# A change to a kernel

A Trainium2 kernel in Tile. Each change is traced through the code before it is run; then its result is given, and at the end why.

## The inputs

From the reference program:

~~~python
D_MODEL = 1024
BATCH = 1
SEQ = 512
DEPTH = 1
HEAD_DIM = 64
N_BRANCHES = 4
BRANCH_WIDTH = D_MODEL // 4
A_HEADS = BRANCH_WIDTH // HEAD_DIM
A_PATTERNS = ((128, 1), (512, 4), (2048, 16))
A_BLOCK = 128
B_HEADS = BRANCH_WIDTH // HEAD_DIM
B_LATENT = D_MODEL // 16
IDX_HEADS = 8
IDX_DIM = 32
TOPK_MAX = 256
TOPK_DIV = 4
Q_BLOCK = 128
C_HEADS = 4
C_KEY_DIM = 32
C_VAL_DIM = BRANCH_WIDTH // C_HEADS
C_GATE_RANK = 16
C_GATE_TAU = 16.0
C_CHUNK = 64
D_HEADS = 4
D_HEAD_SIZE = BRANCH_WIDTH // D_HEADS
D_DECAY_RANK = 16
D_ICLR_RANK = 16
D_GATE_RANK = 32
D_GN_EPS = 64e-5
D_IN_WIDTH = 3 * BRANCH_WIDTH + D_DECAY_RANK + D_ICLR_RANK + D_GATE_RANK
RPB_BUCKETS = 32
RPB_MAX_DIST = 2048
RPB_HEADS = A_HEADS + B_HEADS
MOE_GROUPS = 4
MOE_PER_GROUP = 8
MOE_EXPERTS = MOE_GROUPS * MOE_PER_GROUP
MOE_TOPK = 2
MOE_HIDDEN = 256
DN_ALPHA = (2 * DEPTH) ** 0.25
DN_BETA = (8 * DEPTH) ** -0.25
LN_EPS = 1e-5
IN_WIDTH = sum(w for _, w in IN_SPLITS)
DEPTH_2 = 2
N_BRANCH = 5
def setup_inputs(seed=0):
    out = dict(first_inputs(seed))
    for name, value in second_inputs(seed + 1).items():
        if name != "x":
            out[name + "_2"] = value
    return out
def setup_inputs(seed=0):
    import zlib
    import numpy as np
    out = dict(_drawn_inputs(seed))
    spreads = {}
    factors = {'d_k_k': 63.464,
     'd_gn_b': 8.0,
     'router_g_bias': 3.477,
     'router_e_bias': 4.204,
     'conf_dw_b_2': 10.548,
     'conf_ln_b_2': 18.536,
     'attn_sink_2': 64.0,
     'mem_norm_2': 8.0,
     'hg_lb_logits_2': 7.68,
     'hg_onorm_2': 4.719,
     'conf_ln_g_2': 7.368,
     'rel_bias_2': 4.814}
    for name, (base, spread) in spreads.items():
        noise = np.random.default_rng([zlib.crc32(name.encode()), seed]).standard_normal(out[name].shape)
        drawn = base * np.exp(spread * noise) if base else spread * noise
        out[name] = jnp.asarray(drawn.astype(out[name].dtype))
    for name, factor in factors.items():
        out[name] = (out[name] * factor).astype(out[name].dtype)
    return out
~~~

## The kernel

This version passes the check below. Parts that the changes do not touch are left out, as marked.

~~~python
import math
from contextlib import ExitStack
import numpy as np
import concourse.bass as bass
import concourse.tile as tile
from concourse import mybir
from concourse._compat import with_exitstack
F32 = mybir.dt.float32
F16 = mybir.dt.float16
I32 = mybir.dt.int32
U32 = mybir.dt.uint32
AF = mybir.ActivationFunctionType
# ... lines 13 to 21 left out
RAWB, HLB = 2, 3
MR, MH = 6, 3
# ... lines 24 to 38 left out
def consts():
# ... lines 40 to 51 left out
    m1.append(np.concatenate([incl, strict], 1))
# ... lines 53 to 55 left out
    m1.append(same64 & incl)
# ... lines 57 to 91 left out
for _name, _w in (("mem", 8), ("dw", 62), ("dwb", 2), ("lng", 2), ("lnb", 2), ("sc", 6), ("on", 1), ("lb", 8)):
# ... lines 93 to 95 left out
def pack(inp):
# ... lines 97 to 118 left out
    def put(name, a):
        p[:a.shape[0], P1[name][0]:P1[name][0] + a.shape[1]] = a
# ... lines 121 to 158 left out
    wm = g("w_mem_kv_2")
    f["wm2"] = wm.reshape(2, 8, 128, 2, 256).transpose(0, 3, 2, 1, 4).reshape(2, 2, 128, 2048)
    f["mem"] = g("mem_2")[0].reshape(2, 128, 1024).transpose(1, 0, 2)
    p2 = np.zeros((2, 128, P2_W), np.float32)
    for l in range(2):
        def put2(name, a):
            p2[l, :, P2[name][0]:P2[name][1]] = a
        put2("mem", vec2(g("mem_norm_2")[l]))
# ... lines 167 to 171 left out
        put2("on", np.tile(g("hg_onorm_2")[l], 2)[:, None])
# ... lines 173 to 180 left out
class Kern:
    def __init__(self, ctx, tc, I, O, dbg):
        self.ctx, self.tc, self.I, self.O, self.dbg = ctx, tc, I, O, dbg
        nc = self.nc = tc.nc
        self.V, self.A, self.T, self.G, self.S = nc.vector, nc.scalar, nc.tensor, nc.gpsimd, nc.sync
        self.cp = ctx.enter_context(tc.tile_pool(name="cp", bufs=1))
        self.wp = ctx.enter_context(tc.tile_pool(name="wp", bufs=3))
        self.pm = ctx.enter_context(tc.tile_pool(name="pm", bufs=1, space=PSUM))
# ... lines 189 to 192 left out
    def gtile(self, name, tag, shape=(128, 512), dt=F32):
        self.uid += 1
        return self.pg.tile(list(shape), dt, name=f"{name}{self.uid}", tag=tag, bufs=self.GB[tag])
    def open_mid(self):
# ... lines 197 to 199 left out
        self.mr = self.mp_es.enter_context(self.tc.tile_pool(name="mr", bufs=1, reuse_waits="tile"))
        self.mp = self.mp_es.enter_context(self.tc.tile_pool(name="mp", bufs=1, reuse_waits="tile"))
    def sec(self, name):
        if self.dbg is not None and "_sec" in self.dbg:
            self.dbg["_sec"].append((self.nc.next_id(), name))
# ... lines 205 to 212 left out
        bufs = bufs or {"mm": 2, "mx": 2, "pd": 3, "o": 1}[tag]
        return self.pm.tile([128, 512], F32, tag=tag, name=f"{tag}{self.uid}", bufs=bufs)
    def unit(self, src, n=2048, pool=None, rb=None, hb=None, hpool=None, gp=None, rtag="raw"):
        self.uid += 1
        pool, hpool = pool or self.wp, hpool or self.wp
        raw = pool.tile([128, 2048], F32, tag=rtag, name=f"raw{self.uid}", bufs=rb or RAWB)
        self.S.dma_start(raw[:, :n], src)
        hi = hpool.tile([128, 2048], F16, tag="hi", name=f"hi{self.uid}", bufs=hb or HLB)
        lo = hpool.tile([128, 2048], F16, tag="lo", name=f"lo{self.uid}", bufs=hb or HLB)
        if gp:
            with self.tc.issue_after(gp["A"].ins):
                self.A.activation(hi[:, :n], raw[:, :n], AF.Copy, scale=WS)
                r = self.A.activation(raw[:, :n], raw[:, :n], AF.Copy, scale=WS)
            gp["A"] = r
            with self.tc.issue_after(gp["G"].ins):
                self.G.tensor_tensor(lo[:, :n], raw[:, :n], hi[:, :n], op=OP.subtract)
        else:
            self.A.activation(hi[:, :n], raw[:, :n], AF.Copy, scale=WS)
            self.V.scalar_tensor_tensor(lo[:, :n], raw[:, :n], WS, hi[:, :n], op0=OP.mult, op1=OP.subtract)
        return hi, lo
    def unit8(self, src, **kw):
        hi, lo = self.unit(src, **kw)
# ... lines 235 to 240 left out
    def pipeline(self, jobs, front, mid, back):
        prev = None
        for job in [*jobs, None]:
            s, t = [], []
            for hh in range(2):
                if job:
                    s.append(front(*job, hh))
                if prev:
                    t.append(mid(*prev[0], hh, prev[1][hh]))
# ... lines 250 to 261 left out
    def split(self, hi, lo, src, s):
        r = self.A.activation(hi, src, AF.Copy, scale=s)
        self.V.scalar_tensor_tensor(lo, src, s, hi, op0=OP.mult, op1=OP.subtract)
# ... lines 265 to 276 left out
def phase1(K):
    tc, nc, I = K.tc, K.nc, K.I
    V, A, T, G, S = K.V, K.A, K.T, K.G, K.S
# ... lines 280 to 283 left out
    TB = {"d": 12, "zl": 2, "M": 2, "mk": 2, "ds": 8, "X1": 6, "XX": 2, "Z": 2, "st": 2, "RA": 1,
          "pa": 6, "v": 1, "pb": 5, "s": 3, "pt": 2, "w": 4, "sm": 8, "m8": 2, "bias": 2}
    def big(name, shape, dt=F32):
        return pp.tile(list(shape), dt, name=name, tag=name, bufs=1)
    def tt(name, tag, shape=(128, 512), dt=F32):
        if tag in K.GB:
            return K.gtile(name, tag, shape, dt)
        K.uid += 1
        return pp.tile(list(shape), dt, name=f"{name}{K.uid}", tag=tag, bufs=TB[tag])
    v3 = lambda t: t.rearrange("p (c t) -> p c t", t=128)
    c8 = lambda t: t.rearrange("p (c t) -> p c t", t=64)
    def evac(q, dst, s=SC, eng="A"):
        if eng == "A":
            A.activation(dst, q, AF.Copy, scale=s)
# ... lines 298 to 301 left out
    w0 = [K.wp.tile([128, 2048], F16, tag=t, name=f"w0{t}", bufs=HLB) for t in ("hi", "lo")]
    w0r = K.wp.tile([128, 2048], F32, tag="raw", name="w0r", bufs=RAWB)
    x0r = K.wp.tile([128, 2048], F32, tag="raw", name="x0r", bufs=RAWB)
# ... lines 305 to 330 left out
    P = lambda n, a=0, b=None: p1[:, P1[n][0] + a:(P1[n][1] if b is None else P1[n][0] + b)]
# ... lines 332 to 352 left out
        q = K.ps("mm")
# ... lines 354 to 356 left out
        q = K.ps("mm")
# ... lines 358 to 363 left out
    def shift(q, mcol, name, tag):
        z = tt(name, tag)
        A.activation(z, q, AF.Copy, scale=ms[:, 7 + mcol:8 + mcol])
# ... lines 367 to 374 left out
        if K.dbg and name in K.dbg:
# ... lines 376 to 379 left out
    def proj_d0():
        qs = [K.ps("mm") for _ in range(2)]
        for k in range(8):
            for j, q in enumerate(qs):
                for i, (a, b) in enumerate(((0, 0), (0, 1), (1, 0))):
# ... lines 385 to 390 left out
        A.activation(ik, q, AF.Copy, scale=SC * XS)
# ... lines 392 to 402 left out
    def mixer_d(j):
# ... lines 404 to 410 left out
        A.activation(lw, q, AF.Tanh, scale=0.5, bias=hp[:, j:j + 1])
# ... lines 412 to 421 left out
        A.activation(rn, rn, AF.Exp, scale=-0.5)
        V.tensor_tensor(kk, kk, rn, op=OP.mult)
# ... lines 424 to 426 left out
        A.activation(a, q, AF.Tanh, scale=0.5, bias=hp[:, 2 + j:3 + j])
        V.tensor_scalar(a, a, 0.5, 0.5, op0=OP.mult, op1=OP.add)
# ... lines 429 to 436 left out
        V.tensor_tensor(ea, c, lw, op=OP.subtract)
        A.activation(ea, ea, AF.Exp)
        A.activation(en, c, AF.Exp, scale=-1.0)
# ... lines 440 to 443 left out
        V.tensor_tensor(B, kk, a, op=OP.mult)
        V.tensor_tensor(B, B, en, op=OP.mult)
# ... lines 446 to 450 left out
        V.tensor_tensor(kp, kp, k, op=OP.mult)
        Kh = en
        V.tensor_tensor(Kh, kp, en, op=OP.mult)
# ... lines 454 to 464 left out
        bc = lambda t: t[:, None, :].to_broadcast([t.shape[0], 4, 64])
# ... lines 466 to 470 left out
        for h in range(2):
# ... lines 472 to 480 left out
            M.append(m)
# ... lines 482 to 486 left out
            Xm.append(v4(tt("X", "X1", (128, 256))))
            XT.append(v4(tt("XT", "X1", (128, 256))))
# ... lines 489 to 497 left out
        def kv_part(h):
            b = slice(64 * h, 64 * h + 64)
            qz = K.ps("pd")
            for cc in range(4):
                q = K.ps("pd")
                T.matmul(q[:, 0:256], v3(Kh)[b, cc], RA[b, cc].rearrange("p a t -> p (a t)"), start=True, stop=True)
                mk = tt("mk", "mk", (128, 256))
                V.tensor_tensor(mk, q[:, 0:256], dmask, op=OP.mult)
                T.matmul(qz[:, 256 + 64 * cc:320 + 64 * cc], mk[:, 0:128], VT[:, cc, b], start=True, stop=True)
                T.matmul(qz[:, 64 * cc:64 * cc + 64], mk[:, 128:256], VT[:, cc, b], start=True, stop=True)
            Z.append(tt("Z", "Z", (128, 256)))
# ... lines 509 to 526 left out
        for l in range(1, 6):
            Pm = []
            for h in range(2):
                q = K.ps("pd")
                blocks(q, lambda i, f: M[h][f, i, 128 + f.start:128 + f.stop], Xm[h])
                Pm.append(v4(tt("Pm", "X1", (128, 256))))
# ... lines 533 to 541 left out
        for h in range(2):
            x = tt("XF", "XX")
            XF.append(x)
            G.memset(v3(x)[64:128, :, 0:64], 0.0)
            for f in half:
                A.activation(v3(x)[f, :, f], XT[h][f], AF.Copy)
# ... lines 548 to 572 left out
        for cc in range(4):
            U = v3(U0)[:, cc]
            if state is not None:
# ... lines 576 to 578 left out
            if cc < 3:
# ... lines 580 to 583 left out
                if state is None:
# ... lines 585 to 589 left out
            if state is not None:
                T.matmul(q[:, 0:128], RA[:, cc, 0], state, start=True, stop=False)
            for h in range(2):
                b = slice(64 * h, 64 * h + 64)
                T.matmul(q[:, b], M[h][:, cc, 0:128], U[:, b], start=state is None and h == 0, stop=h == 1)
# ... lines 595 to 603 left out
        A.activation(ys, Y, AF.Square, scale=0.125)
# ... lines 605 to 608 left out
        V.tensor_tensor(Y3, Y3, rb(0), op=OP.mult)
        V.tensor_tensor(y8(ys), VT.rearrange("p c (h d) -> p (c h) d", d=64), b8(bon), op=OP.mult)
        V.tensor_tensor(v3(ys), v3(ys), rb(256), op=OP.add)
        V.tensor_tensor(Y, Y, ys, op=OP.add)
# ... lines 613 to 619 left out
        V.tensor_tensor(ys, q, g, op=OP.mult)
        out_y(3, j, ys, f"yd{j}")
    skew = K.dp.tile([8, 128, 640], F32, name="skew")
    def rel_tables():
        tmp = K.wp.tile([128, 2048], F32, tag="raw", name="reltmp", bufs=RAWB)
# ... lines 625 to 633 left out
    def bias_tile(h):
        t = tt("bias", "bias")
        src = skew[h]
        S.dma_start(t, bass.AP(tensor=src.tensor, offset=src.offset + 127, ap=[[639, 128], [1, 512]]))
        return t
    def attend(q_of, k_of, v_of, bias_h, extra, fin):
        st = {}
        def front(j, i, h):
# ... lines 642 to 651 left out
            if extra[i] is not None:
# ... lines 653 to 675 left out
        K.pipeline([(j, i) for j in range(2) for i in range(4)], front, mid, back)
    def qs_of(w, name, tag):
        out = []
        for j in range(2):
            q = ctile(w, j)
            for h in range(2):
                out.append(tt(name, tag, (128, 2, 512), F16))
                K.stack_q(out[-1], q, h, SC * XS)
        return out
    def proj_a():
# ... lines 686 to 688 left out
        for j in range(2):
            q = ctile(w, j)
            t, z = tt("ak", "pa", (128, 2, 512), F16), tt("akz", "s", (128, 512), F16)
            for h in range(2):
                K.stack_k(t[:, h], z, q, h, SC * XS)
                ks.append(t[:, h])
# ... lines 695 to 703 left out
    def mem_rms():
        t = K.wp.tile([128, 2048], F32, tag="raw", name="memraw", bufs=RAWB)
        S.dma_start(t, I["mem"].rearrange("p a n -> p (a n)"))
        for a in range(2):
            junk = tt("junk", "gt", (128, 1024), F16)
            A.activation(junk, t[:, 1024 * a:1024 * a + 1024], AF.Square, scale=1.0 / 32, accum_out=K.memr[:, a:a + 1])
        K.rstd(K.memr, K.memr, 1e-6)
    Bm = {}
    iqd = K.dp.tile([2, 128, 2, 512], F16, name="iqd")
    def proj_b():
        w = K.unit8(I["w1"][4])
        Bm["iq"] = []
        for j in range(2):
# ... lines 717 to 720 left out
            for hh in range(2):
# ... lines 722 to 724 left out
                Bm["iq"].append(t)
        hi, lo = K.unit(I["w1s"], 576)
# ... lines 727 to 744 left out
        A.activation(kc, q, AF.Copy, scale=XS)
# ... lines 746 to 748 left out
    def index_b():
        ck, iq, ik = Bm["ck"], Bm["iq"], D["ik"]
        neg = Bm["neg"] = [None]
        for i in range(1, 4):
# ... lines 753 to 767 left out
            for _ in range(16):
# ... lines 769 to 772 left out
            neg.append(acc)
# ... lines 774 to 786 left out
    def proj_c():
# ... lines 788 to 796 left out
        for j in range(2):
# ... lines 798 to 801 left out
            og.append(t)
# ... lines 803 to 810 left out
        A.activation(e, e, AF.Exp, scale=-1.0)
        A.activation(e, e, AF.Ln, bias=1.0)
        V.scalar_tensor_tensor(z, z, 0.0, e, op0=OP.min, op1=OP.subtract)
        cum = e
        V.tensor_tensor_scan(cum, rst[:, 0], z, 0.0, op0=OP.mult, op1=OP.add)
        A.activation(z, cum, AF.Exp, scale=1.0 / 16)
# ... lines 817 to 819 left out
        V.tensor_tensor(cq, cq, z, op=OP.mult)
        A.activation(z, cum, AF.Exp, scale=-1.0 / 16)
        V.tensor_tensor(z, z, ck, op=OP.mult)
# ... lines 823 to 825 left out
        A.activation(kd, kd, AF.Exp, scale=1.0 / 16)
        V.tensor_tensor(kd, kd, ck, op=OP.mult)
# ... lines 828 to 874 left out
    def merge(n):
        hi, lo = K.unit(I["wb1"][n])
        wb = (hi.rearrange("p (k n) -> p k n", k=2), lo.rearrange("p (k n) -> p k n", k=2))
        for u in range(4):
            w = K.unit8(I["w1"][12 + 4 * n + u])
            for j in range(2):
                mt = 2 * u + j
# ... lines 882 to 884 left out
                q = K.ps("mm" if n == 0 else "pd")
                K.mm3(q, wb, slice(128 * mt, 128 * mt + 128), (yh[n], yl[n]), slice(0, 512), 2)
                if merged[mt] is None:
                    merged[mt] = tt("mg", "mg")
                    V.scalar_tensor_tensor(merged[mt], g, 1.0, q, op0=OP.add, op1=OP.mult)
                else:
                    V.scalar_tensor_tensor(g, g, 1.0, q, op0=OP.add, op1=OP.mult)
                    G.tensor_tensor(merged[mt], merged[mt], g, op=OP.add)
    def step(name, f, *a, hi=0):
        K.sec(name)
        if hi:
            with tc.high_priority(offset=hi):
# ... lines 897 to 903 left out
    step("memr", mem_rms)
# ... lines 905 to 918 left out
    K.sec("out1")
    mh, ml = [K.mp.tile([128, 8, 512], F16, tag="xe", name=n, bufs=2) for n in ("mh", "ml")]
    for mt in range(8):
        K.split(mh[:, mt], ml[:, mt], merged[mt], 0.5 / WS)
        if K.dbg and "merged" in K.dbg:
            t = tt("dbg", "gt")
            V.tensor_scalar(t, merged[mt], 0.5 / (WS * YS), None, op0=OP.mult)
            K.dump_at("merged", t, mt)
# ... lines 927 to 932 left out
def layer_out(K, ws, x, fin, late=None):
    qs = {}
    late = late or (lambda m: None)
    for m, half in ((0, 0), (1, 0), (0, 1), (1, 1), (2, 0), (2, 1), (3, 0), (3, 1)):
        q = qs[m, half] = K.ps("pd" if half else "mm")
        for i in range(2):
            K.mm3(q[:, 256 * i:256 * i + 256], ws[2 * half + i], slice(0, 256), x, slice(128 * m, 128 * m + 128), 8,
# ... lines 940 to 946 left out
    V = K.V
# ... lines 948 to 951 left out
def ln_apply(K, z, sm, g, b, eng=None):
    V = K.V
    if eng is None:
# ... lines 955 to 958 left out
    K.A.activation(z, z, AF.Identity, scale=sm[:, 14:15], bias=sm[:, 15:16])
    V.tensor_tensor(z, z, g, op=OP.mult)
    eng.tensor_tensor(z, z, b, op=OP.add)
def to_chan(K, hl, m, src, diag=None):
    for d in range(0, 8, 4):
        q = K.ps()
        for i in range(4):
            o, x = q[:, 128 * i:128 * i + 128], src[:, 128 * (d + i):128 * (d + i) + 128]
            if diag is None:
# ... lines 968 to 973 left out
def ln_params(K, i, ts):
    src = K.I["ln1"].rearrange("o (g i n) -> o g i n", g=2, i=2)
    for g, t in enumerate(ts):
        K.S.dma_start(t, src[:, g, i].to_broadcast([128, 1024]))
    return ts
def moe(K):
    ctx, tc, nc, I = K.ctx, K.tc, K.nc, K.I
    V, A, T, G, S = K.V, K.A, K.T, K.G, K.S
    xres, mp = K.xres, K.mp
    SC = 1.0 / (WS * XS)
    def big(name, shape, dt=F32, tag=None, bufs=1):
        K.uid += 1
        return mp.tile(list(shape), dt, name=f"{name}{K.uid}", tag=tag or name, bufs=bufs)
    K.sec("router")
    us = big("us", [128, 128], F16)
    S.dma_start(us, I["us"])
    on = big("on", [128, 128], F16)
# ... lines 991 to 1001 left out
    xth = [K.gtile("xth", "mg", (128, 1024), F16) for _ in range(4)]
    xtl = [K.gtile("xtl", "mg", (128, 1024), F16) for _ in range(4)]
# ... lines 1004 to 1006 left out
    K.sec("out1")
    ws = [K.unit8(I["wo1"][u], hpool=mp if u == 0 else None, hb=MH if u == 0 else None) for u in range(4)]
    lnp = ln_params(K, 0, [K.gtile("lnp", "yy", (128, 1024)) for _ in range(2)])
# ... lines 1010 to 1012 left out
    def fin(m, qs):
        x = xres[:, m]
        for i, q in enumerate(qs):
# ... lines 1016 to 1020 left out
    def late(m):
        x = xres[:, m]
        xc = [K.gtile("xc", "gt", (128, 8, 128), F16) for _ in range(2)]
# ... lines 1024 to 1028 left out
        A.activation(x, x, AF.Copy, scale=ALPHA)
    layer_out(K, ws, K.cur, fin, late)
    K.sec("router")
# ... lines 1032 to 1044 left out
    V.tensor_tensor(t4, i4(4), b4(gf, 4), op=OP.is_equal)
# ... lines 1046 to 1062 left out
    V.tensor_tensor(ohs, oh[0], oh[1], op=OP.add)
    q = K.ps()
    for m in range(4):
        for mm in range(m):
            T.matmul(q[:, 32 * m:32 * m + 32], on, ohs[:, mm], start=mm == 0, stop=False)
        T.matmul(q[:, 32 * m:32 * m + 32], us, ohs[:, m], start=m == 0, stop=True)
    for mm in range(4):
# ... lines 1070 to 1074 left out
        V.tensor_tensor(lw, oh[k], rk, op=OP.mult)
# ... lines 1076 to 1086 left out
    def gather(OH, xe, cs):
        n = cs.stop - cs.start
        nd = 512 // n
        for d in range(0, 8, nd):
            for a, xt in enumerate((xth, xtl)):
# ... lines 1092 to 1097 left out
                if a == 0:
                    A.activation(dst, src, AF.Copy)
# ... lines 1100 to 1107 left out
    V.tensor_scalar(idx, sl, 2047.0, None, op0=OP.min)
# ... lines 1109 to 1112 left out
    V.tensor_reduce(pt, t5, axis=AX.X, op=OP.add)
# ... lines 1114 to 1122 left out
    K.sec("moe")
# ... lines 1124 to 1126 left out
    def munit(src):
# ... lines 1128 to 1130 left out
        if 0 <= e < 2:
            raw = dict(pool=K.ap, rb=1, rtag=("ah", "al")[e])
        else:
            r = (i + 2 if e < 0 else i) % (MR + RAWB)
            raw = dict(pool=K.mr, rb=MR) if r < MR else dict(pool=K.wp, rb=RAWB)
        part = dict(hpool=K.wp, hb=HLB) if i % (MH + HLB) < HLB else dict(hpool=mp, hb=MH)
        return K.unit(src, gp=marks if i in GP else None, **raw, **part)
    def up(e0, pr, xe):
        q = K.ps("mm")
        for s in range(2):
            w = [r3(munit(I["mgu"][e0 + i, s]), 8) for i in range(2)]
            for k in range(8):
                for n, (a, b) in enumerate(((0, 0), (0, 1), (1, 0))):
# ... lines 1144 to 1152 left out
    def down(e0, h):
# ... lines 1154 to 1160 left out
        for half in range(2):
            hs = slice(512 * half, 512 * half + 512)
            q = K.ps("pd")
            for k in range(2):
                for n, (a, b) in enumerate(((0, 0), (0, 1), (1, 0))):
# ... lines 1166 to 1168 left out
            A.activation(ye[:, hs], q, AF.Copy, scale=1.0 / (WS * YS))
# ... lines 1170 to 1187 left out
    K.moe_out = ysl, idx, wt
def moe_dense(K, mp, over, oh, wt, xt):
    tc, nc, I = K.tc, K.nc, K.I
    V, A, T, G, S = K.V, K.A, K.T, K.G, K.S
# ... lines 1192 to 1195 left out
    gmd = K.dp.tile([32, 128, 4], F32, name="gmd")
    g2 = lambda k: oh[k].rearrange("p m e -> p e m")
    w2 = lambda k: wt[:, k][:, None, :].to_broadcast([128, 32, 4])
    V.tensor_tensor(gm, g2(0), w2(0), op=OP.mult)
    V.tensor_tensor(gt, g2(1), w2(1), op=OP.mult)
    V.tensor_tensor(gm, gm, gt, op=OP.add)
    S.dma_start(gmd.rearrange("e p m -> p e m"), gm)
    tile8 = lambda name, dt: mp.tile([128, 8192 // mybir.dt.size(dt)], dt, name=name, tag="xe", bufs=2)
    def unit(src, name):
        raw = tile8(f"{name}r", F32)
        S.dma_start(raw, src)
        hl = tile8(f"{name}s", F16)
        K.split(hl[:, 0:2048], hl[:, 2048:4096], raw, WS)
        return hl[:, 0:2048], hl[:, 2048:4096]
    rv = nc.values_load(over[0:1, 0:1], min_val=0, max_val=512)
    with tc.If(rv > 64):
        V.memset(wt, 0.0)
        i16 = mp.tile([128, 128], F16, name="i16")
        V.tensor_copy(i16, K.ident)
        xc = K.act()
        for a in range(2):
            for k in range(8):
                q = K.ps()
                for m in range(4):
                    T.matmul(q[:, 128 * m:128 * m + 128], xt[a][m][:, 128 * k:128 * k + 128], i16, start=True, stop=True)
                A.activation(xc[a][:, k], q, AF.Copy)
        with tc.For_i(0, 32, 1) as e:
            gc = mp.tile([128, 4], F32, name="dgc")
            S.dma_start(gc, gmd[bass.ds(e, 1)].rearrange("e p m -> p (e m)"))
            V.tensor_scalar(gc, gc, 1.0 / (WS * YS), None, op0=OP.mult)
            qs = []
            for s in range(2):
                w = unit(I["mgu"][bass.ds(e, 1), s].rearrange("e p n -> p (e n)"), f"dgu{s}")
                w = tuple(t.rearrange("p (k n) -> p k n", k=8) for t in w)
                for j in range(2):
                    q = K.ps("pd" if s else "mx")
                    K.mm3(q, w, slice(128 * j, 128 * j + 128), xc, slice(0, 512), 8)
                    qs.append(q)
            t = K.gtile("dh", "yy", (128, 2, 2, 512), F16)
            hh, hl = t[:, 0], t[:, 1]
            for j in range(2):
                h = K.gtile("dh", "gt")
                A.activation(h, qs[j], AF.Tanh, scale=0.5 * SC)
                V.scalar_tensor_tensor(h, h, 1.0, qs[j], op0=OP.add, op1=OP.mult)
                V.scalar_tensor_tensor(h, h, 0.5 * SC * SC, qs[2 + j], op0=OP.mult, op1=OP.mult)
                K.split(hh[:, j], hl[:, j], h, YS)
            wd = unit(I["mdn"][bass.ds(e, 1)].rearrange("e p n -> p (e n)"), "ddn")
            wd = tuple(t.rearrange("p (k n) -> p k n", k=2) for t in wd)
            for m in range(4):
                for half in range(2):
                    hs = slice(512 * half, 512 * half + 512)
                    q = K.ps("pd")
                    K.mm3(q, wd, hs, (hh, hl), slice(128 * m, 128 * m + 128), 2, stat_w=False)
                    V.scalar_tensor_tensor(xres[:, m, hs], q, gc[:, m:m + 1], xres[:, m, hs], op0=OP.mult, op1=OP.add)
def phase2(K):
    tc, nc, I = K.tc, K.nc, K.I
    V, A, T, G, S = K.V, K.A, K.T, K.G, K.S
    pc = K.ctx.enter_context(tc.tile_pool(name="pc", bufs=1, reuse_waits="tile"))
    cur = [pc]
    ident, bones = K.ident, K.bones
    xres = K.xres
    SC = 1.0 / (WS * XS)
    def big(name, shape, dt=F32, tag=None, bufs=1, pool=None):
        K.uid += 1
        return (pool or cur[0]).tile(list(shape), dt, name=f"{name}{K.uid}", tag=tag or name, bufs=bufs)
    TB = {"hp": 8, "hw": 10, "hs": 4, "s4": 6, "c": 6, "ct": 2, "up": 3, "yh": 3, "yl": 3, "y0": 2, "gt": 3, "mg": 4, "sm": 12,
          "os": 4, "os2": 4}
    KE = G
    def tt(name, tag, shape=(128, 512), dt=F32):
        return big(name, shape, dt, tag, TB[tag])
    v3 = lambda t: t.rearrange("p (c t) -> p c t", t=128)
    c8 = lambda t: t.rearrange("p (c t) -> p c t", t=64)
    K.sec("p2init")
    rst = big("rst", [128, 512], F16)
    V.memset(rst, 1.0)
    V.memset(c8(rst)[:, :, 0:1], 0.0)
    onesf = big("onesf", [128, 128])
    V.memset(onesf, 1.0)
    def evac(q, dst, s=SC, eng="A"):
        if eng == "A":
# ... lines 1276 to 1299 stand in the diff
            S.dma_start(w, I["wm2"][l, u].rearrange("p (k n) -> p k n", k=8))
            q = K.ps("mm")
            for a in range(2):
                c = slice(128 * a, 128 * a + 128)
                for k in range(8):
                    m = mT[k // 2][:, k % 2]
# ... lines 1306 to 1316 stand in the diff
            out.append(t)
        return out
    prm, kvs = [], []
    for l in range(2):
        t = big("p2t", [128, P2_W], tag=f"p2t{l}")
        S.dma_start(t, I["p2"][l])
        d = {n: t[:, a:b] for n, (a, b) in P2.items()}
        x = big("p2x", [128, 128], tag=f"p2x{l}")
        V.tensor_scalar(x[:, 8:16], d["mem"], XS, None, op0=OP.mult)
        d["memx"] = x[:, 8:16]
        V.tensor_scalar(x[:, 16:78], d["dw"], 0.5 * SC, None, op0=OP.mult)
        d["dwx"] = x[:, 16:78]
        V.tensor_scalar(x[:, 78:79], d["on"], 0.5 * SC, None, op0=OP.mult)
        d["onx"] = x[:, 78:79]
        if l == 1:
            lb = d["lb"]
            mx, e0, e1, li = x[:, 80:84], x[:, 84:88], x[:, 88:92], x[:, 92:96]
            V.tensor_tensor(mx, lb[:, 0:4], lb[:, 4:8], op=OP.max)
            V.tensor_tensor(e0, lb[:, 0:4], mx, op=OP.subtract)
            V.tensor_tensor(e1, lb[:, 4:8], mx, op=OP.subtract)
            A.activation(x[:, 84:92], x[:, 84:92], AF.Exp)
            V.tensor_tensor(e0, e0, e1, op=OP.add)
            V.reciprocal(e0, e0)
            V.tensor_tensor(e1, e1, e0, op=OP.mult)
            V.tensor_scalar(li, e1, -1.0, 1.0, op0=OP.mult, op1=OP.add)
            d["lb1"], d["lb1i"] = e1, li
        d["sink"] = big("sink", [128, 8], tag=f"sink{l}")
        S.dma_start(d["sink"][:, 0:4], I["sink"][l].to_broadcast([128, 4]))
        V.tensor_scalar(d["sink"][:, 4:8], d["sink"][:, 0:4], -1.0, None, op0=OP.mult)
        prm.append(d)
    def row(src):
        K.uid += 1
        t = cur[0].tile([128, 1024], F32, name=f"row{K.uid}", tag="row", bufs=2)
        S.dma_start(t, src.to_broadcast([128, 1024]))
        return t
    def pre_norm(l, m, hl, pre):
        x = xres[:, m]
        s = tt("pns", "os2", (128, 4))
        junk = tt("junk", "gt", (128, 1024), F16)
        A.activation(junk, x, AF.Square, scale=1.0 / 32, accum_out=s[:, 0:1])
        K.rstd(s[:, 1:2], s[:, 0:1], 1e-6)
        hn = big("hn", [128, 1024], tag="mg", bufs=TB["mg"] if l else 2)
        if l:
            V.scalar_tensor_tensor(hn, x, s[:, 1:2], pre, op0=OP.mult, op1=OP.mult)
            to_chan(K, hl, m, hn)
        else:
            G.tensor_tensor(hn, x, pre, op=OP.mult)
            d = big("dr", [128, 128], tag="dr", bufs=2)
            A.activation(d, ident, AF.Copy, scale=s[:, 1:2])
            to_chan(K, hl, m, hn, d)
    skew = K.dp.tile([4, 128, 512], F32, name="skew2")
    def rel_tables():
        tmp = K.wp.tile([128, 2048], F32, tag="raw", name="reltmp2", bufs=RAWB)
        oh, radd, rel = tmp[0:32, 0:512], tmp[0:4, 512:1024], tmp[0:4, 1024:1536]
        S.dma_start(oh, I["oh"][:, 640:1152])
        S.dma_start(radd, I["rel_add2"])
        S.dma_start(tmp[0:32, 1536:1540], I["rel2"])
        q = K.ps()
        T.matmul(q[0:4], tmp[0:32, 1536:1540], oh, start=True, stop=True)
        V.tensor_tensor(rel, q[0:4], radd, op=OP.add)
        S.dma_start(skew, rel[:, None, :].to_broadcast([4, 128, 512]))
    def combine(ygs, lnp, pre):
        ysl, idx, wt = K.moe_out
        X = K.act()
        def gather(m):
            for k in range(2):
                G.indirect_dma_start(out=ygs[m, k], out_offset=None, in_=ysl,
                                     in_offset=bass.IndirectOffsetOnAxis(ap=idx[:, k, m:m + 1], axis=0))
        sms = [tt("lns", "os", (128, 16)) for _ in range(4)]
        def stats(m):
            x = xres[:, m]
            for k in range(2):
                V.scalar_tensor_tensor(x, ygs[m, k], wt[:, k, m:m + 1], x, op0=OP.mult, op1=OP.add)
            s = sms[m]
            junk = tt("junk", "gt", (128, 1024), F16)
            A.activation(junk, x, AF.Copy, scale=-1.0 / 1024, accum_out=s[:, 0:1])
            A.activation(junk, x, AF.Square, bias=s[:, 0:1], accum_out=s[:, 1:2])
            V.tensor_scalar(s[:, 12:13], s[:, 0:1], -1.0, None, op0=OP.mult)
            V.tensor_scalar(s[:, 13:14], s[:, 1:2], 1.0 / 1024, None, op0=OP.mult)
            K.rstd(s[:, 14:15], s[:, 13:14], 1e-5)
        def apply(m):
            ln_apply(K, xres[:, m], sms[m], lnp[:, 0], lnp[:, 1], None)
            K.dump_at("x2", xres[:, m], m)
        def pre_n(m):
            pre_norm(0, m, X, pre)
        for m in range(4):
            gather(m)
        for f, m in ((stats, 0), (apply, 0), (stats, 1), (pre_n, 0), (apply, 1), (stats, 2), (pre_n, 1), (apply, 2),
                     (stats, 3), (pre_n, 2), (apply, 3), (pre_n, 3)):
            f(m)
        return X
    with (tc.tile_pool(name="cb", bufs=1, side="right", reuse_waits="tile") as cb,
          tc.tile_pool(name="mk", bufs=1, reuse_waits="tile") as mk,
          tc.tile_pool(name="mc", bufs=1, reuse_waits="tile") as mc):
        cur[0] = mc
        lnp = mk.tile([128, 2, 1024], F32, name="lnp")
        pre = mk.tile([128, 1024], F32, name="pre0")
        ygs = {(m, k): cb.tile([128, 1024], F32, name=f"yg{m}{k}") for m in range(4) for k in range(2)}
        K.sec("combine")
        def spread(dst, src):
            S.dma_start(dst[0:1], src)
            for i in range(0, dst.shape[1], 512):
                q = K.ps("pd")
                T.matmul(q, onesf[0:1], dst[0:1, i:i + 512], start=True, stop=True)
                A.activation(dst[:, i:i + 512], q, AF.Copy)
        ln = I["ln1"].rearrange("o (g i n) -> o g i n", g=2, i=2)
        for g in range(2):
            spread(lnp[:, g], ln[:, g, 1])
        spread(pre, I["pre"][0])
# ... lines 1426 to 1434 stand in the diff
    def layer(l, X):
        p2 = prm[l]
        W = I["w2"]
        def ctile(w, j):
            q = K.ps("mm")
            K.mm3(q, w, slice(128 * j, 128 * j + 128), X, slice(0, 512), 8)
            return q
        ready = {}
        def unit(u):
            return ready.pop(u, None) or K.unit8(W[l, u])
        def ahead(*us):
            for u in us:
                ready[u] = K.unit8(W[l, u])
        def csbuf(u, name, tag, s=SC):
            w = unit(u)
            out = []
            for j in range(2):
                t = tt(name, tag)
                evac(ctile(w, j), t, s)
                out.append(t)
            return out
        def silu_tile(q, name, tag):
            t = tt(name, tag)
            A.activation(t, q, AF.Tanh, scale=0.5 * SC)
            V.scalar_tensor_tensor(t, t, 1.0, q, op0=OP.add, op1=OP.mult)
            return t
        def silu2(u, name, tag):
            w = unit(u)
            return [silu_tile(ctile(w, j), name, tag) for j in range(2)]
        yh, yl = {}, {}
        def ytile(n):
            yh[n] = tt("yh", "yh" if n else "y0", shape=(128, 2, 512), dt=F16)
            yl[n] = tt("yl", "yl" if n else "y0", shape=(128, 2, 512), dt=F16)
        def out_y(n, j, src, s):
            K.split(yh[n][:, j], yl[n][:, j], src, s * YS)
            if K.dbg and f"y{l}_{n}_{j}" in K.dbg:
                t = tt("dbg", "gt")
                V.tensor_scalar(t, src, s, None, op0=OP.mult)
                K.dump(f"y{l}_{n}_{j}", t)
        H = {}
        def proj_h(j):
            w = unit(3 * j)
            if j == 0:
                qs = [K.ps("mm"), K.ps("mm")]
                for t in (slice(0, 384), slice(384, 512)):
                    for i in range(2):
                        K.mm3(qs[i][:, t], w, slice(128 * i, 128 * i + 128), X, t, 8)
            for d in (1, 0):
                q = ctile(w, 1 - d) if j else qs[1 - d]
                g, t = tt("hg", "hp"), tt("hf", "hp")
                V.tensor_scalar(g, q, SC, -80.0, op0=OP.mult, op1=OP.max)
                A.activation(g, g, AF.Exp, scale=-1.0)
                A.activation(g, g, AF.Ln, bias=1.0)
                A.activation(t, g, AF.Exp, scale=-1.0)
                if l == 0:
                    V.tensor_scalar(g, g, -1.0, None, op0=OP.mult)
                else:
                    c = 2 * d + j
                    V.tensor_scalar(t, t, p2["lb1i"][:, c:c + 1], p2["lb1"][:, c:c + 1], op0=OP.mult, op1=OP.add)
                    A.activation(g, t, AF.Ln)
                V.tensor_scalar(t, t, -1.0, 1.0, op0=OP.mult, op1=OP.add)
                H["g", d], H["k", d] = g, t
            w = unit(1 + 3 * j)
            H["q"] = tt("hq", "hp")
            evac(ctile(w, 0), H["q"])
            H["z"] = silu_tile(ctile(w, 1), "hz", "hp")
            if j == 0:
                w = unit(2)
                iT = H["i"] = big("iT", [128, 4, 256])
                for m in range(4):
                    q = K.ps("mm")
                    K.mm3(q[:, 0:256], w, slice(0, 256), X, slice(128 * m, 128 * m + 128), 8, stat_w=False)
                    evac(q[:, 0:256], iT[:, m])
        def mixer_h(j):
            if j == 0:
                ytile(0)
            kf, kb, gf, gb, qq, sz, iT = H["k", 0], H["k", 1], H["g", 0], H["g", 1], H["q"], H["z"], H["i"]
            a, e = gf, tt("he", "hw")
            V.tensor_tensor_scan(a, rst, gf, 0.0, op0=OP.mult, op1=OP.add)
            G.memset(e[:, 0:1], 0.0)
            V.tensor_tensor_scan(e[:, 1:512], gb[:, 0:511], rst[:, 1:512], 0.0, op0=OP.add, op1=OP.mult)
            sm = tt("hs", "hs", shape=(128, 2, 8))
            V.tensor_copy(sm[:, 0], c8(a)[:, :, 63])
            V.tensor_tensor(sm[:, 1], c8(e)[:, :, 63], c8(gb)[:, :, 63], op=OP.add)
            dec = tt("hd", "hs", shape=(128, 2, 8))
            A.activation(dec, sm, AF.Exp)
            sc = tt("sc", "hw").rearrange("p (h c t) -> p h c t", h=2, t=64)
            KK = tt("KK", "hw")
# ... lines 1523 to 1532 left out
            for h, q in enumerate(scores(KK, qq)):
                V.tensor_tensor(sc[:, h], q, m24(6), op=OP.mult)
            for lv in range(6):
                hw = 1 << lv
                nb = 512 // (2 * hw)
                hv = lambda t: t.rearrange("p (n two h) -> p n two h", two=2, h=hw)
                QQ, KK = tt("QQ", "hw"), tt("KK", "hw")
                am = hv(a)[:, :, 0, hw - 1:hw].to_broadcast([128, nb, hw])
                em = hv(e)[:, :, 1, 0:1].to_broadcast([128, nb, hw])
# ... lines 1542 to 1550 left out
                for h, q in enumerate(scores(KK, QQ)):
                    V.copy_predicated(sc[:, h], m24(lv).bitcast(I32), q)
            y, ss = tt("hy", "hw"), tt("hss", "hw")
# ... lines 1554 to 1564 left out
            KF, KB = tt("KF", "hw"), tt("KB", "hw")
# ... lines 1566 to 1570 left out
            QF, QB = tt("QF", "hw"), tt("QB", "hw")
# ... lines 1572 to 1577 left out
            for d, kk in enumerate((KF, KB)):
# ... lines 1579 to 1590 left out
                st = tt("hS", "hw")
                s8 = c8(st)
                order = list(range(8)) if d == 0 else list(range(7, -1, -1))
# ... lines 1594 to 1596 left out
                SS.append(s8)
            o = K.ps("pd")
            for c in range(8):
                parts = [(SS[0], QF)] * (c > 0) + [(SS[1], QB)] * (c < 7)
                for i, (S2, Q2) in enumerate(parts):
# ... lines 1602 to 1615 left out
        def proj_conf():
# ... lines 1617 to 1619 left out
            for j in range(2):
                q = ctile(w, j)
                t = tt("cb", "ct")
                A.activation(t, q, AF.Tanh, scale=0.5 * SC)
                u = tt("cu", "up", shape=(128, 544))
# ... lines 1625 to 1627 left out
                us.append(u)
            Cf["z"] = silu2(7, "cz", "c")
        def conformer():
            ytile(1)
            cs = []
            for j in range(2):
# ... lines 1634 to 1640 left out
                cs.append(c)
# ... lines 1642 to 1664 left out
        def shortconv():
# ... lines 1666 to 1669 left out
            for j in range(2):
                q = ctile(w, j)
                u = tt("su", "up", shape=(128, 544))
# ... lines 1673 to 1680 left out
                cs.append(c)
# ... lines 1682 to 1689 left out
        def proj_win():
# ... lines 1691 to 1699 left out
            z = tt("akz", "hw", (128, 512), F16)
# ... lines 1701 to 1705 left out
                q = K.ps("mm")
# ... lines 1707 to 1709 left out
        def window():
# ... lines 1711 to 1713 left out
            def front(j, i, hh):
                h = 2 * j + hh
                if i == 0:
                    bt = st["b", hh] = tt("wb", "hw")
                    src = skew[h]
                    S.dma_start(bt[:, 0:384], bass.AP(tensor=src.tensor, offset=src.offset + 127, ap=[[511, 128], [1, 384]]))
# ... lines 1720 to 1727 left out
                s = tt("s", "hw")[:, 0:nk]
                V.scalar_tensor_tensor(s, q[:, 0:nk], 0.125 / (XS * XS), bt[:, x0:x0 + nk], op0=OP.mult, op1=OP.add)
                sm = tt("sm", "sm", shape=(128, 4))
# ... lines 1731 to 1738 left out
            def mid(j, i, hh, s):
# ... lines 1740 to 1743 left out
                pt = tt("pt", "hw")
# ... lines 1745 to 1762 left out
        def proj_mem():
            w = unit(15)
            Mm["q"] = []
            for j in range(2):
                q = ctile(w, j)
                for hh in range(2):
                    t = tt("mq", "s4", (128, 2, 512), F16)
                    K.stack_q(t, q, hh, SC * XS)
                    Mm["q"].append(t)
            Mm["z"] = silu2(16, "mz", "s4")
        def memattn():
            ytile(4)
            mq, sz = Mm["q"], Mm["z"]
            kt, vt = kvs[l]
            MS = 0.125 / (XS * XS)
            st = {}
            def front(j, i2, hh):
# ... lines 1780 to 1785 left out
                sm = tt("sm", "sm", shape=(128, 6))
                V.tensor_reduce(sm[:, 0:2], q.rearrange("p (a n) -> p a n", a=2), axis=AX.X, op=OP.max)
                V.tensor_scalar(sm[:, 0:2], sm[:, 0:2], -MS, None, op0=OP.mult)
                s = tt("s", "hw")
# ... lines 1790 to 1797 left out
            def mid(j, i2, hh, s):
# ... lines 1799 to 1802 left out
                pt = tt("pt", "hw")
# ... lines 1804 to 1819 left out
        def merge(n):
            hi, lo = K.unit(I["wb2"][l, n])
            wb = (hi.rearrange("p (k n) -> p k n", k=2), lo.rearrange("p (k n) -> p k n", k=2))
            for u in range(4):
                w = K.unit8(I["wg2"][l, n, u])
                for j in range(2):
                    mt = 2 * u + j
                    q = ctile(w, j)
                    g = tt("g", "gt")
                    A.activation(g, q, AF.Tanh, scale=0.5 * SC)
                    q = K.ps("mx" if n == 2 else "pd")
                    K.mm3(q, wb, slice(128 * mt, 128 * mt + 128), (yh[n], yl[n]), slice(0, 512), 2)
                    if merged[mt] is None:
                        if j == 0:
                            mg = tt("mg", "mg", (128, 1024))
                        merged[mt] = mg[:, 512 * j:512 * j + 512]
                        V.scalar_tensor_tensor(merged[mt], g, 1.0, q, op0=OP.add, op1=OP.mult)
                    else:
                        V.scalar_tensor_tensor(g, g, 1.0, q, op0=OP.add, op1=OP.mult)
                        G.tensor_tensor(merged[mt], merged[mt], g, op=OP.add)
        def step(name, f, *a, hi=0):
            K.sec(f"{name}{l}")
            if hi:
                with tc.high_priority(offset=hi):
                    return f(*a)
            return f(*a)
        HI = 100000
        if l == 0:
            step("rel", rel_tables)
        step("proj_h0", proj_h, 0)
        step("sc", ahead, 9, 10, hi=HI)
        step("mix_h0", mixer_h, 0)
        step("sc", shortconv)
        step("proj_cf", proj_conf)
        step("proj_h1", proj_h, 1)
        step("mix_h1", mixer_h, 1)
        step("mg_sc", merge, 2)
        step("conf", conformer)
        step("proj_mem", proj_mem)
        step("proj_win", proj_win)
        step("mem", memattn, hi=HI // 2)
        step("win", window, hi=HI // 2)
        step("mg_cf", merge, 1)
        step("mg_hg", merge, 0)
        step("mg_mem", merge, 4)
        step("mg_win", merge, 3)
        K.sec(f"out2{l}")
        hl = [tt("mhl", "hp", (128, 2, 512), F16) for _ in range(8)]
        for mt in range(8):
            K.split(hl[mt][:, 0], hl[mt][:, 1], merged[mt], 0.5 / WS)
        mparts = tuple(Parts(lambda k, t, a=a: hl[k][:, a, t]) for a in range(2))
        raw = K.wp.tile([128, 2048], F32, tag="raw", name=f"rawo{l}", bufs=RAWB)
        S.dma_start(raw, I["wo2"][l, 0])
        w4 = [[tt("uo", "s4", (128, 4, 256), F16) for _ in range(2)] for _ in range(2)]
        for i in range(2):
            f = lambda t: t.rearrange("p k n -> p (k n)")
            K.split(f(w4[0][i]), f(w4[1][i]), raw[:, 1024 * i:1024 * i + 1024], WS)
        ws = [tuple(Parts(lambda k, n, a=a: w4[a][k // 4][:, k % 4, n]) for a in range(2))]
        ws += [K.unit8(I["wo2"][l, u]) for u in range(1, 4)]
        post = row(I["post"][l])
        if l == 0:
            pre = row(I["pre"][1])
            X = K.act()
        CO = 1.0 / (WS * YS)
        def fin(m, qs):
            s = tt("osm", "os", (128, 4))
            x = xres[:, m]
            for i in range(2):
                junk = tt("junk", "gt", (128, 512), F16)
                A.activation(junk, qs[i], AF.Square, scale=CO / 32, accum_out=s[:, i:i + 1])
            V.tensor_tensor(s[:, 2:3], s[:, 0:1], s[:, 1:2], op=OP.add)
            K.rstd(s[:, 3:4], s[:, 2:3], 1e-6)
            z = tt("z", "mg", (128, 1024))
            for i in range(2):
                n = slice(512 * i, 512 * i + 512)
                V.scalar_tensor_tensor(z[:, n], qs[i], s[:, 3:4], post[:, n], op0=OP.mult, op1=OP.mult)
                V.scalar_tensor_tensor(x[:, n], z[:, n], CO, x[:, n], op0=OP.mult, op1=OP.add)
            K.dump_at(f"x{l + 3}", x, m)
            if l == 1:
                S.dma_start(K.O["out"][128 * m:128 * m + 128], x)
            else:
                pre_norm(l + 1, m, X, pre)
# ... lines 1902 to 1910 stand in the diff
        K.S.dma_start(getattr(K, n), K.I[n])
def setup(K):
    V, cp = K.V, K.cp
    K.ident = cp.tile([128, 128], F32, name="ident")
    K.bones = cp.tile([128, 128], F32, name="bones")
    K.head2 = cp.tile([128, 2], F32, name="head2")
    K.memr = cp.tile([128, 2], F32, name="memr")
    mhalf = cp.tile([128, 8], F32, name="mhalf")
    V.memset(mhalf, -0.5)
    def rstd(out, ms, eps):
        K.G.tensor_scalar(out, ms, eps, None, op0=OP.add)
        return K.G.tensor_tensor(out, out, mhalf[:, 0:ms.shape[-1]], op=OP.pow)
    K.rstd = rstd
@with_exitstack
def tile_all(ctx, tc, I, O, dbg=None):
    K = Kern(ctx, tc, I, O, dbg)
    setup(K)
    with tc.tile_pool(name="pg", bufs=1, side="right") as K.pg:
        K.cur = phase1(K)
        moe(K)
        K.mp_es.close()
    phase2(K)
def kernel(**inputs):
    import concourse.bacc as _bacc
    from concourse.bass_utils import run_bass_kernel_spmd as _run
    nc = _bacc.Bacc("TRN2", target_bir_lowering=False, num_devices=1)
    arrays, I = {}, {}
    for name, a in pack(inputs).items():
        arrays[f"in_{name}_dram"] = a
        I[name] = nc.dram_tensor(f"in_{name}_dram", a.shape, mybir.dt.from_np(a.dtype), kind="ExternalInput").ap()
    out = nc.dram_tensor("out_0_dram", (512, 1024), F32, kind="ExternalOutput").ap()
    with tile.TileContext(nc, schedule_with_timeline_sim=True) as tc:
        tile_all(tc, I, {"out": out})
    r = _run(nc, [arrays], core_ids=[0])
    return r.results[0]["out_0_dram"].reshape(1, 512, 1024)
~~~

## The check

Each version is built for the chip and then run in the instruction-level simulator with its race detector on. The run must end, and the outputs must be finite and agree with the reference within bounds. A version can fail by a data race, a semaphore race, a deadlock, NaN or inf, wrong values, a read of memory that it has not written, or a refusal by the build. The simulator fills memory that was never written with NaN and refuses most reads of bytes that still belong to an earlier tile. Tile gives a tile its slot at its first write; tiles of one tag take their slots in the order in which the code first writes them, while other ready work may be reordered; a deadlock over slots is found when the kernel is built.

## Change 1, to the kernel above

~~~diff
--- before.py
+++ after.py
@@ -1276,24 +1276,24 @@
             A.activation(dst, q, AF.Copy, scale=s)
         else:
             V.tensor_scalar(dst, q, s, None, op0=OP.mult)
-    def mem_kv(l, tile2, wtile, after=None):
-        mt = [[tile2("memt", (128, 512)) for _ in range(2)] for _ in range(2)]
-        ws = [wtile(f"wm{l}{u}") for u in range(2)]
-        if after is not None:
-            for t in (*mt[0], *mt[1], *(w[:, 0] for w in ws)):
-                V.tensor_copy(t[:, 0:1], after[:, 0:1])
+    def mem_T(pools):
+        mt = [[pools[0].tile([128, 512], F32, name=f"memt{a}{i}") for i in range(2)] for a in range(2)]
         for a in range(2):
             for i in range(2):
                 S.dma_start(mt[a][i], I["mem"][:, a, 512 * i:512 * i + 512])
         for a in range(2):
             for i in range(2):
                 A.activation(mt[a][i], mt[a][i], AF.Copy, scale=K.memr[:, a:a + 1])
-        mT = [tile2("mT", (128, 2, 256)) for _ in range(4)]
+        mT = [[p.tile([128, 2, 256], F32, name=f"mT{l}{i}") for i in range(4)] for l, p in enumerate(pools)]
         for d in range(8):
             q = K.ps("pd")
             for a in range(2):
                 T.transpose(q[:, 128 * a:128 * a + 128], mt[a][d // 4][:, 128 * (d % 4):128 * (d % 4) + 128], ident)
-            A.activation(mT[d // 2][:, d % 2], q[:, 0:256], AF.Copy, scale=prm[l]["mem"][:, d:d + 1])
+            for l in range(2):
+                A.activation(mT[l][d // 2][:, d % 2], q[:, 0:256], AF.Copy, scale=prm[l]["mem"][:, d:d + 1])
+        return mT
+    def mem_kv(l, mT, pool):
+        ws = [pool.tile([128, 8, 256], F32, name=f"wm{l}{u}") for u in range(2)]
         out = []
         for u in range(2):
             w = ws[u]
@@ -1306,11 +1306,11 @@
                     x, y = (m[:, c], w[:, k]) if u else (w[:, k, c], m)
                     T.matmul(q[:, 256 * a:256 * a + 256], x, y, start=k == 0, stop=k == 7)
             if u:
-                t = big("mkv", [128, 2, 256], tag="mkv1", pool=pc)
+                t = big("mkv", [128, 2, 256], tag=f"mkv1{l}", pool=pc)
                 evac(q, t.rearrange("p a n -> p (a n)"), 1.0)
             else:
-                t = big("mkv", [128, 2, 2, 256], F16, tag="mkv0", pool=pc)
-                z = tile2("mkz", (128, 2, 256), F16)
+                t = big("mkv", [128, 2, 2, 256], F16, tag=f"mkv0{l}", pool=pc)
+                z = pool.tile([128, 2, 256], F16, name=f"mkz{l}")
                 for a in range(2):
                     for hh in range(2):
                         K.stack_k(t[:, a, hh], z[:, a], q[:, 256 * a:256 * a + 256], hh, XS)
@@ -1426,9 +1426,10 @@
         with tc.high_priority(offset=100000):
             X = combine(ygs, lnp, pre)
         K.sec("memkv0")
-        with tc.high_priority(offset=-600):
-            kvs.append(mem_kv(0, lambda name, shape, dt=F32: mk.tile(
-                list(shape), dt, name=name, tag=name, bufs=4), lambda name: mk.tile([128, 8, 256], F32, name=name)))
+        with tc.high_priority(offset=0):
+            mT = mem_T((mk, cb))
+            for l, pool in enumerate((mk, cb)):
+                kvs.append(mem_kv(l, mT[l], pool))
     cur[0] = K.ctx.enter_context(tc.tile_pool(name="p2", bufs=1, reuse_waits="tile"))
     m2 = big("m2", [128, 7, 64])
     S.dma_start(m2, I["m2"])
@@ -1902,9 +1903,6 @@
         layer_out(K, ws, mparts, fin)
         return X
     X = layer(0, X)
-    K.sec("memkv1")
-    kvs.append(mem_kv(1, lambda name, shape, dt=F32: tt(name, "hw", shape, dt),
-                      lambda name: K.wp.tile([128, 8, 256], F32, tag="raw", name=name, bufs=RAWB)))
     layer(1, X)
 def load_consts(K):
     for n in ("ident", "bones", "head2"):
~~~

### Trace

**Step 1. Hunks in order.**
- `mem_kv(l, tile2, wtile, after=None)` is split. `mem_T(pools)` allocates four `memt{a}{i}` [128,512] F32 in `pools[0]`, and `mT{l}{i}` [128,2,256] F32, four in each pool. The scaling and transposes run once. Each PSUM `pd` tile is evacuated twice, with `prm[0]["mem"]` and `prm[1]["mem"]`.
- `mem_kv(l, mT, pool)` allocates `wm{l}0`, `wm{l}1` [128,8,256] F32 in `pool`.
- The results get tags `mkv1{l}` and `mkv0{l}` in `pc`; the scratch is `mkz{l}` in `pool`.
- The call site builds both layers inside the `cb`/`mk`/`mc` block, with priority offset 0 instead of -600.
- The `memkv1` section between the layers disappears, together with its use of `hw` and `raw` slots.

**Step 2. Do the untagged tiles collapse onto one slot?** All new `tile` calls give a name and no tag, in pools with `bufs=1`. If the default tag were one shared key, four live `memt` tiles would want one slot. The passing line `ygs = {(m, k): cb.tile([128, 1024], F32, name=f"yg{m}{k}") ...}` holds eight untagged tiles in the same pool: `gather(m)` fills all of them in code before `stats(0)` reads. The key likely follows the name. The new names are memt00, memt01, memt10, memt11; mT00..mT03; mT10..mT13; wm00, wm01, wm10, wm11; mkz0, mkz1. None repeats, and each gets its own slot.

**Step 3. Index walk of `mem_T`.** `enumerate(pools)` gives l=0 with `mk`, l=1 with `cb`.
- d=0: transposes of `mt[0][0][:,0:128]` and `mt[1][0][:,0:128]` fill q columns 0..255. Both evacuations read q[:,0:256] and write `mT[0][0][:,0]` and `mT[1][0][:,0]`, scaled by column 0 of each norm.
- d=3: `mt[a][0][:,384:512]`, destination `mT[l][1][:,1]`.
- d=7: `mt[a][1][:,384:512]`, destination `mT[l][3][:,1]`, scale column 7.

Eight trips times 256 columns cover all four tiles of each layer. The inner `for l in range(2)` shadows nothing needed afterwards. ScalarE may read PSUM and write SBUF F32, and the scale is a [128,1] F32 pointer.

**Step 4. Are the scales and inputs written?** `prm` is filled for both l before this block, by `S.dma_start(t, I["p2"][l])` with `"mem"` a view of it, and the tags `p2t0`, `p2t1` stay distinct. `K.memr` was finished by `mem_rms` in phase 1. Scaling `mt` in place once, then transposing once, gives what two independent calls gave: the memory input and `memr` do not depend on l.

**Step 5. `mem_kv`.** With u=0 and k=0, `m = mT[0][:,0]` is [128,256], `w[:,0,c]` is [128,128], output columns 0..255 for a=0. With k=7, `m = mT[3][:,1]`. For u=1 the stationary is `m[:,c]` and the moving operand `w[:,7]`. The a=1 group follows the a=0 group completely (k loop inside), so its `start=True` clears bits only; the finished sums of a=0 are kept, as the Trainium skill's "PSUM — Partial Sum Buffer" says that flag clears bits, not data. Weights are loaded from `I["wm2"][l, u]`, whose packing has two layers of two units at 2048 columns, matching 8×256.

**Step 6. Do the results live long enough?** The two calls append (mkv00, mkv10) and (mkv01, mkv11). `memattn` reads `kt, vt = kvs[l]`. If the tags had stayed shared, layer 1's first write would wait for layer 0's readers, yet the write now precedes them in code. `tag=f"mkv1{l}"` and `tag=f"mkv0{l}"` close that. `pc` comes from `K.ctx`, so it outlives both layers; `mT`, `wm` and `mkz` are used only inside the `with` block.

**Step 7. Space during combine.** Bytes per partition:
- `mk`: lnp 8192 + pre 4096 + memt 8192 + mT 8192 + wm 16384 + mkz 1024 = 46080.
- `cb`: ygs 32768 + mT 8192 + wm 16384 + mkz 1024 = 58368.
- `mc`: gt 6144, hn 8192, dr 1024, small 384 = 15744.
- `wp`: raw 16384, hi and lo 24576 = 40960.
- `pc`: rst 1024, onesf 512, p2t 768, p2x 1024, sink 64, mkv 8192 = 11584.
- `xres` 16384, and the `ah`/`al` pair 16384 (taking `K.act` to be that pair).
- `cp`: about 1120.

The sum is 206624 against about 208 KiB, per "SBUF — State Buffer". It fits by about 6 KiB.

**Step 8. Space in the layers.** `pc` grows by 4096 there. The printed `p2` tags: hp 16384, hw 20480, hs 256, s4 12288, c 12288, ct 4096, up 6528, yh 6144, yl 6144, y0 4096, gt 6144, mg 16384, sm 384, os and os2 256, iT 4096, row 8192, m2 1792 = 125952. With `pc` 11584, `wp` 40960, `xres` 16384, `ah`/`al` 16384 and `cp` 1120 the sum is 212384. About 450 bytes remain, less a few tens for `idx` and `wt`. This is tight but under the limit; hidden allocations in omitted lines could alter it, and the printed lines show no overflow.

**Step 9. Slot order and deadlock.** `mem_T` takes eight `pd` tiles over three slots. Each is released by two ScalarE copies whose destinations are unique slots, so none waits on later work. `mem_kv` takes four `mm` tiles in all, evacuated into `pc` tiles of their own. No new code holds `raw`, `gt` or `hw`. With `memkv1` gone, the `hw` and `raw` order in layer 1 loses entries and gains none. The two `pd` readers are both on ScalarE and the next TensorE write waits for both through Tile's dependencies.

**Step 10. Region reuse.** `cb` now reaches about 25 KiB deeper from the right, over bytes formerly of `pg` or `mp`. It and the later `p2` both carry `reuse_waits="tile"`, and the new `memt`, `mT` and `wm` tiles are written by DMA or ScalarE before they are read; `mkz` goes to `K.stack_k`, whose body is omitted, with the same shape and dtype as before. Priority 0 changes timing, while Tile's tracked dependencies still order the accesses.

**Step 11. Weighing.** No index, lifetime or slot fault follows from the printed lines. The riskiest new access is layer 1's `kvs[1]`, written before layer 0 reads `kvs[0]`; the per-layer tags close it. What remains is a possible refusal for space, with roughly half a KiB left by the layer sum. The forecast is a pass.

Verdict before the run: it passes the check (chance of passing: 79 in 100).

### Result

The version passed the check.

## Why change 1 passed

A near version deadlocked:

~~~text
DeadlockException: Deadlock detected!
Tile mkv1248_9893 (needed by I-9895, InstActivation from kernel.py::263) is waiting for a slot of tag 'mkv0' of pool 'pc' (bufs=1); all of that tag's slots are held by mkv1236_9803.
Tile hi1271_10237 (needed by I-10239, InstActivation from kernel.py::230) is waiting for a slot of tag 'hi' of pool 'wp' (bufs=3); all of that tag's slots are held by hi1253_9945, hi1260_10065, hi1265_10126.
Tile mm1254_9949 (needed by I-9951, InstMatmult from kernel.py::275) is waiting for a slot of tag 'mm' of pool 'pm' (bufs=2); all of that tag's slots are held by mm1247_9876, mm1249_9908.
[cut]
~~~

From that version to this one (the hunks that bear on the fault; one other is left out):

~~~diff
--- before.py
+++ after.py
@@ -1277,24 +1277,22 @@
         else:
             V.tensor_scalar(dst, q, s, None, op0=OP.mult)
-    def mem_kv(l, tile2, wtile, after=None):
-        mt = memt or [[tile2("memt", (128, 512)) for _ in range(2)] for _ in range(2)]
-        ws = [wtile(f"wm{u}") for u in range(2)]
-        if after is not None:
-            for t in (*mt[0], *mt[1], *(w[:, 0] for w in ws)):
-                V.tensor_copy(t[:, 0:1], after[:, 0:1])
-        if not memt:
-            memt.extend(mt)
-            for a in range(2):
-                for i in range(2):
-                    S.dma_start(mt[a][i], I["mem"][:, a, 512 * i:512 * i + 512])
-            for a in range(2):
-                for i in range(2):
-                    A.activation(mt[a][i], mt[a][i], AF.Copy, scale=K.memr[:, a:a + 1])
-        mT = [tile2("mT", (128, 2, 256)) for _ in range(4)]
+    def mem_T(pools):
+        mt = [[pools[0].tile([128, 512], F32, name=f"memt{a}{i}") for i in range(2)] for a in range(2)]
+        for a in range(2):
+            for i in range(2):
+                S.dma_start(mt[a][i], I["mem"][:, a, 512 * i:512 * i + 512])
+        for a in range(2):
+            for i in range(2):
+                A.activation(mt[a][i], mt[a][i], AF.Copy, scale=K.memr[:, a:a + 1])
+        mT = [[p.tile([128, 2, 256], F32, name=f"mT{l}{i}") for i in range(4)] for l, p in enumerate(pools)]
         for d in range(8):
             q = K.ps("pd")
             for a in range(2):
                 T.transpose(q[:, 128 * a:128 * a + 128], mt[a][d // 4][:, 128 * (d % 4):128 * (d % 4) + 128], ident)
-            A.activation(mT[d // 2][:, d % 2], q[:, 0:256], AF.Copy, scale=prm[l]["mem"][:, d:d + 1])
+            for l in range(2):
+                A.activation(mT[l][d // 2][:, d % 2], q[:, 0:256], AF.Copy, scale=prm[l]["mem"][:, d:d + 1])
+        return mT
+    def mem_kv(l, mT, pool):
+        ws = [pool.tile([128, 8, 256], F32, name=f"wm{l}{u}") for u in range(2)]
         out = []
         for u in range(2):
@@ -1309,9 +1307,9 @@
                     T.matmul(q[:, 256 * a:256 * a + 256], x, y, start=k == 0, stop=k == 7)
             if u:
-                t = big("mkv", [128, 2, 256], tag="mkv1", pool=pc)
+                t = big("mkv", [128, 2, 256], tag=f"mkv1{l}", pool=pc)
                 evac(q, t.rearrange("p a n -> p (a n)"), 1.0)
             else:
-                t = big("mkv", [128, 2, 2, 256], F16, tag="mkv0", pool=pc)
-                z = tile2("mkz", (128, 2, 256), F16)
+                t = big("mkv", [128, 2, 2, 256], F16, tag=f"mkv0{l}", pool=pc)
+                z = pool.tile([128, 2, 256], F16, name=f"mkz{l}")
                 for a in range(2):
                     for hh in range(2):
@@ -1429,10 +1427,8 @@
             X = combine(ygs, lnp, pre)
         K.sec("memkv0")
-        with tc.high_priority(offset=-600):
-            kvs.append(mem_kv(0, lambda name, shape, dt=F32: mk.tile(
-                list(shape), dt, name=name, tag=name, bufs=4), lambda name: mk.tile([128, 8, 256], F32, name=name)))
-        with tc.high_priority(offset=-700):
-            kvs.append(mem_kv(1, lambda name, shape, dt=F32: cb.tile(
-                list(shape), dt, name=name, tag=name, bufs=4), lambda name: cb.tile([128, 8, 256], F32, name=name + "1")))
+        with tc.high_priority(offset=0):
+            mT = mem_T((mk, cb))
+            for l, pool in enumerate((mk, cb)):
+                kvs.append(mem_kv(l, mT[l], pool))
     cur[0] = K.ctx.enter_context(tc.tile_pool(name="p2", bufs=1, reuse_waits="tile"))
     m2 = big("m2", [128, 7, 64])
~~~

The easiest place to break is the lifetime of layer 0's memory keys and values. Both `mem_kv` calls now come before `X = layer(0, X)`, while `memattn` reads `kt, vt = kvs[l]` inside the layer. The tags `f"mkv0{l}"` and `f"mkv1{l}"` give each layer its own slot in `pc`, so layer 1's writes need no release from layer 0.

The near version also built both layers early, but kept `tag="mkv0"` and `tag="mkv1"` with one buffer. Its message shows mkv1248 waiting for the slot held by mkv1236, whose last readers are in layer 0's `memattn`. Meanwhile mm1247 and mm1249 hold both `mm` slots, and mm1254 waits for one. By the numbering, mm1247 is likely the PSUM tile whose evacuation fills mkv1248, and mm1254 likely belongs to layer 0's first projection. Layer 0 therefore cannot advance to the reads that would free mkv1236.

The earlier passing kernel shared the tags safely because it called `mem_kv(1, ...)` after `layer(0, X)`. The rule comes from the stated slot behaviour and the message: a tile's first write waits for a free slot of its tag. Whether the per-layer tags alone would cure the near version was not run.

On a chip. No chip run of this version is shown, and a pass in the simulator leaves that open.

The trace in hindsight. The forecast was right. Step 6 decided it: with shared tags, layer 1's first write would wait for readers that come later in code. Step 9 adds that the `mm` tiles drain into `pc` tiles of their own, which the near version's message confirms as the other half of the cycle. The space sums recount to 206624 and 212384 against about 212,800. Both rest on left-out lines for `xres` and on the guess that `K.act` is the `ah`/`al` pair; the build settles that the space suffices. The pass also settles Step 2's doubt about name-keyed slots and Step 10's about reused regions, in the simulator only.

To carry over. When a producer for a later layer is moved ahead of the earlier layer's consumers, check that every result tag has a slot for each live copy, and whether a blocked evacuation would hold PSUM slots that those consumers need.
